# A change to a kernel

A Trainium2 kernel in Tile for eight cores. Each change is traced through the code before it is run; then its result is given, and at the end why.

## The inputs

From the reference program:

~~~python
D_MODEL = 2048
BATCH = 1
SEQ = 256
DEPTH = 1
HEAD_DIM = 64
NSA_HEADS = 16
NSA_KV_HEADS = 2
NSA_HPG = NSA_HEADS // NSA_KV_HEADS
CMP_LEN = 32
CMP_STRIDE = 16
CMP_HIDDEN = 128
SLC_BLOCK = 64
N_SELECT = 16
NSA_WINDOW = 512
FORCE_BONUS = 1e4
SWA_HEADS = 16
SWA_KV_HEADS = 2
SWA_HPG = SWA_HEADS // SWA_KV_HEADS
SWA_WINDOW = 128
REL_BUCKETS = 32
REL_EXACT = 16
REL_MAX_DIST = 2048
PEER_HEADS = 8
PEER_NKEYS = 128
PEER_EXPERTS = PEER_NKEYS * PEER_NKEYS
PEER_QDIM = 256
PEER_TOPK = 16
PEER_CHUNK = 128
Q_BLOCK = 128
NEG = -1e30
RMS_EPS = 1e-6
NSA_Q_W = NSA_HEADS * HEAD_DIM
NSA_KV_W = NSA_KV_HEADS * HEAD_DIM
NSA_GATE_W = NSA_HEADS * 3
SWA_Q_W = SWA_HEADS * HEAD_DIM
SWA_KV_W = SWA_KV_HEADS * HEAD_DIM
MIX_WIDTH = NSA_Q_W + SWA_Q_W
PROJ_SPLITS = (NSA_Q_W, NSA_KV_W, NSA_KV_W, NSA_KV_W, NSA_KV_W, NSA_KV_W, NSA_KV_W, NSA_GATE_W, SWA_Q_W, SWA_KV_W, SWA_KV_W)
PROJ_WIDTH = sum(PROJ_SPLITS)
SLC_OFFSETS = (-1, 0, 1, 2, 3)
_drawn_inputs = setup_float32
def setup_float32(seed: int = 0) -> dict:
    key = jax.random.key(0)
    ks = jax.random.split(key, 18)
    def nrm(k, shape, s):
        return jax.random.normal(k, shape, jnp.float32) * s
    return {
        'x': nrm(ks[0], (BATCH, SEQ, D_MODEL), 1.0),
        'attn_norm': 1.0 + nrm(ks[1], (DEPTH, D_MODEL), 0.02),
        'w_in': nrm(ks[2], (DEPTH, D_MODEL, PROJ_WIDTH), D_MODEL ** -0.5),
        'cmp_pos_k': nrm(ks[3], (DEPTH, CMP_LEN, HEAD_DIM), 0.1),
        'cmp_w1_k': nrm(ks[4], (DEPTH, CMP_LEN * HEAD_DIM, CMP_HIDDEN), (CMP_LEN * HEAD_DIM) ** -0.5),
        'cmp_w2_k': nrm(ks[5], (DEPTH, CMP_HIDDEN, HEAD_DIM), CMP_HIDDEN ** -0.5),
        'cmp_pos_v': nrm(ks[6], (DEPTH, CMP_LEN, HEAD_DIM), 0.1),
        'cmp_w1_v': nrm(ks[7], (DEPTH, CMP_LEN * HEAD_DIM, CMP_HIDDEN), (CMP_LEN * HEAD_DIM) ** -0.5),
        'cmp_w2_v': nrm(ks[8], (DEPTH, CMP_HIDDEN, HEAD_DIM), CMP_HIDDEN ** -0.5),
        'sinks': nrm(ks[9], (DEPTH, SWA_HEADS), 0.5),
        'w_out': nrm(ks[10], (DEPTH, MIX_WIDTH, D_MODEL), MIX_WIDTH ** -0.5),
        'ffn_norm': 1.0 + nrm(ks[11], (DEPTH, D_MODEL), 0.02),
        'peer_wq': nrm(ks[12], (DEPTH, D_MODEL, PEER_HEADS * PEER_QDIM), D_MODEL ** -0.5),
        'peer_subkeys': nrm(ks[13], (DEPTH, 2, PEER_NKEYS, PEER_QDIM // 2), (PEER_QDIM // 2) ** -0.5),
        'peer_u': nrm(ks[14], (DEPTH, PEER_EXPERTS, D_MODEL), D_MODEL ** -0.5),
        'peer_v': nrm(ks[15], (DEPTH, PEER_EXPERTS, D_MODEL), (PEER_HEADS * PEER_TOPK) ** -0.5),
        'rel_bias': nrm(ks[16], (REL_BUCKETS, NSA_HEADS + SWA_HEADS), 0.5),
        'final_norm': 1.0 + nrm(ks[17], (D_MODEL,), 0.02),
    }
def setup_float32(seed=0):
    import zlib
    import numpy as np
    out = dict(_drawn_inputs(seed))
    spreads = {}
    factors = {'attn_norm': 7.101,
     'cmp_pos_k': 8.0,
     'sinks': 21.704,
     'ffn_norm': 41.139,
     'final_norm': 8.0,
     'cmp_pos_v': 8.0}
    for name, (base, spread) in spreads.items():
        noise = np.random.default_rng([zlib.crc32(name.encode()), seed]).standard_normal(out[name].shape)
        drawn = base * np.exp(spread * noise) if base else spread * noise
        out[name] = jnp.asarray(drawn.astype(out[name].dtype))
    for name, factor in factors.items():
        out[name] = (out[name] * factor).astype(out[name].dtype)
    return out
def setup_inputs():
    return {k: jnp.asarray(v).astype(jnp.bfloat16) for k, v in setup_float32(0).items()}
~~~

## The kernel

This version passes the check below. Parts that the changes do not touch are left out, as marked.

~~~python
import math
from contextlib import ExitStack
import ml_dtypes
import numpy as np
import concourse.bass as bass
from concourse import mybir
BF = mybir.dt.bfloat16
F32 = mybir.dt.float32
U16 = mybir.dt.uint16
ACT = mybir.ActivationFunctionType
ALU = mybir.AluOpType
AX = mybir.AxisListType
# ... lines 13 to 42 left out
def kernel(tc, ins, outs):
    nc = tc.nc
    out = outs[0]
    pid = nc.partition_id()
    grp = pid // 4
    sub = pid % 4
# ... lines 49 to 55 left out
    c_bk = nc.inline_tensor(bk.astype(ml_dtypes.bfloat16), name="c_bk")
# ... lines 57 to 62 left out
    def allgather(dst, src):
        with tc.collective(replica_groups=RG, shared_outs=[dst], sems=1) as cc:
            inc = cc.remote_dma_broadcast_einops(dst, src, remote_sem=cc.sems[0], repeat="R p f -> S p R f")
            cc.wait_inc(cc.sems[0], inc, acquire=[dst])
    def alltoall(dst, src, pattern):
        with tc.collective(replica_groups=RG, shared_outs=[dst], sems=1) as cc:
            inc = cc.remote_dma_broadcast_einops(dst, src, remote_sem=cc.sems[0], rearrange=pattern)
            cc.wait_inc(cc.sems[0], inc, acquire=[dst])
    V, S, T, G, SP = nc.vector, nc.scalar, nc.tensor, nc.gpsimd, nc.sync
    with ExitStack() as top:
        top.enter_context(tc.manual_schedule())
        const = top.enter_context(tc.sbuf_pool(name="const", bufs=1))
        big = top.enter_context(tc.sbuf_pool(name="big", bufs=20))
        psG = top.enter_context(tc.psum_pool(name="psG", bufs=6))
# ... lines 77 to 84 stand in the diff
        def uload(n=1, held=False):
            for _ in range(n):
                e = ustate["load"]
                if e >= 16:
                    return
                ustate["load"] += 1
                un = big.tile([128, 2048], BF, name="un", tag="uv")
# ... lines 92 to 97 stand in the diff
                h = ustate["half"]
                if h >= 32:
                    return
                ustate["half"] += 1
                e, hb = divmod(h, 2)
                if hb == 0:
                    UT.append(big.tile([128, 16, 128], BF, name="ut", tag="uv"))
                un = un_tiles[e]
                pt = psU.tile([128, 8, 128], BF, name="ptu", tag="psU")
                for k in range(8):
                    T.transpose(pt[:, k, :], un[:, 128 * (8 * hb + k) : 128 * (8 * hb + k) + 128], idb)
                dst = UT[e][:, 8 * hb : 8 * hb + 8, :]
                if engs[i % len(engs)] == "v":
                    V.tensor_copy(dst, pt[:])
                else:
                    S.copy(dst, pt[:])
        cbt = const.tile([128, 400], BF, name="cbt")
        cft = const.tile([128, 130], F32, name="cft")
        idb = cbt[:, 0:128]
# ... lines 117 to 119 left out
        idf = cft[:, 0:128]
# ... lines 121 to 126 left out
        gfin = const.tile([128, 256], BF, name="gfin")
        skT = const.tile([128, 2, 128], F32, name="skT")
        wqp = const.tile([128, 16, 256], BF, name="wqp")
        HSt = [const.tile([128, 256 + 2 * t], F32, name=f"HS{t}") for t in range(2)]
        XG = [const.tile([128, 8, 256 + 2 * t], F32, name=f"XG{t}", tag=f"xg{t}") for t in range(2)]
        def rstd_cols(ssq, n, name):
            t = const.tile([128, n], F32, name=name + "_ms")
            V.tensor_scalar(t[:], ssq, 1.0 / 2048.0, EPS, ALU.mult, ALU.add)
            r = const.tile([128, n], F32, name=name)
            G.tensor_tensor(r[:], t[:], mhalf[:, 0:n], ALU.pow)
            return r
        with ExitStack() as mx:
            mp = mx.enter_context(tc.sbuf_pool(name="mp", bufs=1))
            wk = mx.enter_context(tc.sbuf_pool(name="wk", bufs=3))
            G.memset(mhalf[:], -0.5)
            G.memset(ones_f[:], 1.0)
            rb = mp.tile([33, 4], BF, name="rb")
            G.memset(rb[32:33, :], 1.0)
            KCs = mp.tile([64, 80], F32, name="KCs")
            G.memset(KCs[:], 0.0)
            xr = mp.tile([128, 2, 2048], BF, name="xr", tag="m8c")
            xv = ins["x"][0].rearrange("(a p) d -> p a d", p=128)
            bkt = mp.tile([33, 1024], BF, name="bkt", tag="bk")
# ... lines 150 to 158 stand in the diff
                sl = slice(512 * c, 512 * c + 512)
                SP.dma_start(out=xr[:, :, sl], in_=xv[:, :, sl])
            W = ins["w_in"][0].rearrange("(k p) c -> p k c", p=128)
            wkv = mp.tile([128, 16, 256], BF, name="wkv", tag="mka")
            wq = mp.tile([128, 16, 262], BF, name="wq")
            kcol = 960 + 256 * sub + 64 * grp + (sub // 3) * (2864 - 1792)
            for half in range(2):
                ks = slice(8 * half, 8 * half + 8)
                SP.dma_start(out=wkv[:, ks, :], in_=W[:, ks, bass.ds(kcol, 256)])
            SP.dma_start(out=cft[:], in_=c_f[:, :])
            gat32 = mp.tile([128, 16], F32, name="gat32")
            gp = psU.tile([128, 16], BF, name="gp", tag="psU")
            T.transpose(gp[:], gatn[:], idb[0:16, 0:16])
            V.tensor_copy(gat32[:], gp[:])
# ... lines 173 to 175 left out
            TBr = mp.tile([128, 4, 384], BF, name="TBr", tag="tp")
            def bias_rows():
                for kind in range(2):
                    fp = psU.tile([2, 512], F32, name="fp", tag="psU")
# ... lines 180 to 246 stand in the diff
            for a in range(2):
                T.transpose(kvp[a][:], Pk[:, a, :], idf)
            vn = Pkv[:, :, 1].rearrange("p a w q -> p a q w")
            for a in range(2):
                S.copy(KSb[:, a, 0], vn[:, a])
                V.tensor_sub(KSb[:, a, 1], vn[:, a], KSb[:, a, 0])
            V.tensor_copy(KS[0:64, 0:128], kvp[0][0:64, :])
# ... lines 254 to 282 stand in the diff
                    pt = pg([128, 128], BF, name="pt3")
                    T.transpose(pt[:], skn[:, i], idb)
                    S.copy(skT[:, i, :], pt[:])
                pt = pg([128, 2], BF, name="pt5")
                T.transpose(pt[:], gfb[:], idb[0:2, 0:2])
                V.tensor_copy(gff[:], pt[:])
                for t in range(2):
                    pt = pg([128, 256], BF, name="pt4")
                    for a in range(2):
# ... lines 292 to 339 stand in the diff
            Vt = mp.tile([128, 3, 2, 2, 64], BF, name="Vt")
            G.tensor_copy(Vt[:].rearrange("p b a h d -> p b (a h d)"), KA[:].bitcast(BF)[:, bass.ds(grp * 4 + 1, 3), 256:512])
            sg = mp.tile([128, 2, 2, 3], F32, name="sg")
            o_sb = mp.tile([128, 2, 4, 64], F32, name="o_sb")
            oS = [mp.tile([128, 2, 256], BF, name=f"oS{ab}") for ab in range(2)]
            oA = [mp.tile([128, 8, 2, 256], BF, name=f"oA{ab}", tag=("m8a", "m8b")[ab]) for ab in range(2)]
            sma = mp.tile([128, 4, 3], F32, name="sma")
            mna = mp.tile([128, 4, 3], F32, name="mna")
            cfa = mp.tile([128, 4, 3], F32, name="cfa")
            units = [(1, h, a) for h in range(2) for a in range(2)] + [(0, h, a) for h in range(2) for a in range(2)]
            st = [dict() for _ in units]
            def logits(u):
                kind, h, a = units[u]
                n = 128 * (a + 1)
                j0 = 128 * (1 - a)
                d = st[u]
                q = qT[:, 2 * kind + h, 128 * a : 128 * a + 128]
                ps = pg([128, 2, 256], name="lg")
                if kind:
                    T.matmul(ps[:, 0, 0:n], q, kT[:, 2, 0:n], start=True, stop=True)
                else:
                    T.matmul(ps[:, :, 0:n], q, kT[:, 0:2, 0:n], start=True, stop=True)
                p = wk.tile([128, 2, 256], BF, name="p")
                d["p"] = p
                bias = TB[:, 2 * kind + h, j0 : j0 + n]
                if kind:
                    mn = wk.tile([128, 1], F32, name="mnb")
                    sm = wk.tile([128, 2], F32, name="smb")
                    d["sm"] = sm
                    V.tensor_tensor_reduce(ps[:, 0, 0:n], ps[:, 0, 0:n], bias, -1.0, nsnk[:, h : h + 1], ALU.add, ALU.min, mn[:])
                    S.activation(p[:, 0, 0:n], ps[:, 0, 0:n], ACT.Exp, bias=mn[:], scale=-1.0, accum_out=sm[:, 0:1])
                    S.activation(sm[:, 1:2], nsnk[:, h : h + 1], ACT.Exp, bias=mn[:], scale=-1.0)
                else:
                    for br in range(2):
                        mn = mna[:, u - 4, 1 + br : 2 + br]
                        V.tensor_tensor_reduce(ps[:, br, 0:n], ps[:, br, 0:n], bias, -1.0, BIG, ALU.add, ALU.min, mn)
                    for br in range(2):
                        mn = mna[:, u - 4, 1 + br : 2 + br]
                        S.activation(p[:, br, 0:n], ps[:, br, 0:n], ACT.Exp, bias=mn, scale=-1.0, accum_out=sma[:, u - 4, 1 + br : 2 + br])
            def ptrans(u):
                kind, h, a = units[u]
                d = st[u]
                pt = pg([128, 2, 2, 128], BF, name="pta")
                pT = wk.tile([128, 2, 2, 128], BF, name="pTa")
                d["pT"] = pT
                nb = 1 if kind else 2
                for br in range(nb):
                    for s in range(a + 1):
                        T.transpose(pt[:, br, s, :], d["p"][:, br, 128 * s : 128 * s + 128], idb)
                cp = S.copy if (kind or a == 0) else V.tensor_copy
                cp(pT[:, 0:nb, 0 : a + 1, :], pt[:, 0:nb, 0 : a + 1, :])
            def pvm(u):
                kind, h, a = units[u]
                d = st[u]
                nb = 1 if kind else 2
                pv = pg([128, 2, 64], name="pv")
                for br in range(nb):
                    for s in range(a + 1):
                        for hl in range(2):
                            T.matmul(pv[:, br, :], d["pT"][:, br, s, :], Vt[:, 2 if kind else br, s, hl, :], start=(s == 0 and hl == 0), stop=(s == a and hl == 1))
                o = o_sb[:, a, 2 * kind + h, :]
                if kind:
                    rs = wk.tile([128, 1], F32, name="rsb")
                    V.tensor_add(rs[:], d["sm"][:, 0:1], d["sm"][:, 1:2])
                    V.reciprocal(rs[:], rs[:])
                    V.tensor_scalar(o, pv[:, 0, :], rs[:], None, ALU.mult)
                else:
# ... lines 407 to 413 stand in the diff
                for a in range(2):
                    T.transpose(po[:, 128 * a : 128 * a + 128], o_sb[:, a, 2 * ab : 2 * ab + 2, :].rearrange("p h d -> p (h d)"), idf)
                S.copy(oS[ab][:, 0, :], po[:])
                V.tensor_sub(oS[ab][:, 1, :], po[:], oS[ab][:, 0, :])
                allgather(oA[ab][:].rearrange("p r h f -> p r (h f)"), oS[ab][:].rearrange("p h f -> p (h f)"))
# ... lines 419 to 423 left out
            def compress1():
                hp = pg([128, 2, 2, 16], name="hp")
                for i in range(2):
                    for j in range(8):
                        for w in range(2):
                            T.matmul(hp[:, i], w1[:, i, j, w, :], X2[:, i, j, w], start=(j == 0 and w == 0), stop=(j == 7 and w == 1))
# ... lines 430 to 435 left out
                V.tensor_tensor(z[:], z[:], zc[:, :, 0, 15:16].to_broadcast([128, 2, 15]), ALU.add)
                V.tensor_mul(z2[:], z[:], z[:])
                V.tensor_scalar(z2[:], z2[:], 0.044715, 1.0, ALU.mult, ALU.add)
                V.tensor_mul(z2[:], z2[:], z[:])
                S.activation(z2[:], z2[:], ACT.Tanh, scale=math.sqrt(2.0 / math.pi))
                V.scalar_tensor_tensor(hh[:], z2[:], 1.0, z[:], ALU.add, ALU.mult)
                V.tensor_scalar(w2f[:, 0, :].rearrange("p (w q) -> p w q", w=2), w2[:, 0, :].rearrange("p (q w) -> p w q", w=2), 0.5, None, ALU.mult)
                V.tensor_scalar(w2f[:, 1, :], w2[:, 1, :], 0.5, None, ALU.mult)
                return hh
            def compress2(hh):
                cp = pg([64, 128], name="cp")
                T.matmul(cp[:, 0:15], w2f[:, 0, :], hh[:, 0, :], start=True, stop=True)
                T.matmul(cp[0:15, 64:128], hh[:, 1, :], w2f[:, 1, :], start=True, stop=True)
# ... lines 449 to 454 left out
            c0 = cfa[:, :, 0]
            def cmp_logits():
                V.tensor_copy(kcT[:], KC[0:64, bass.ds(grp * 4, 1), 0:15].rearrange("p o f -> p (o f)"))
                G.tensor_copy(vcc[:].rearrange("p h d -> p (h d)"), KC[:].bitcast(BF)[0:15, bass.ds(grp * 4, 1), 32:160].rearrange("p o f -> p (o f)"))
                lgc = pg([128, 4, 16], name="lgc")
                for u in range(4):
                    _, h, a = units[4 + u]
                    T.matmul(lgc[:, u, 0:15], qT[:, h, 128 * a : 128 * a + 128], kcT[:], start=True, stop=True)
                for u in range(4):
                    _, h, a = units[4 + u]
                    j0 = 31 + 128 * (1 - a)
                    V.tensor_tensor_reduce(lgc[:, u, 0:15], lgc[:, u, 0:15], TB[:, h, j0 : j0 + 225 : 16], -1.0, BIG, ALU.add, ALU.min, mna[:, u, 0:1])
                for u in range(4):
                    S.activation(pc[:, u, 0:15], lgc[:, u, 0:15], ACT.Exp, bias=mna[:, u, 0:1], scale=-1.0, accum_out=sma[:, u, 0:1])
            def cmp_trans():
                ptc = pg([16, 4, 128], BF, name="ptc")
                for u in range(4):
                    T.transpose(ptc[0:15, u, :], pc[:, u, 0:15], idb)
                S.copy(pTc[0:15], ptc[0:15])
                V.reciprocal(c0, sma[:, :, 0])
                V.tensor_mul(c0.rearrange("p (h a) -> p h a", h=2), c0.rearrange("p (h a) -> p h a", h=2), sg[:, :, :, 0].rearrange("p a h -> p h a"))
                V.tensor_scalar(c0[:, 0::2], c0[:, 0::2], rowok, None, ALU.mult)
            def cmp_pv():
                pvc = pg([128, 4, 64], name="pvc")
                for u in range(4):
                    for hl in range(2):
                        T.matmul(pvc[:, u, :], pTc[0:15, u, :], vcc[:, hl, :], start=hl == 0, stop=hl == 1)
# ... lines 482 to 522 stand in the diff
                HSv = HSt[t][:, 0:256].bitcast(BF).rearrange("p (h f) -> p h f", h=2)
                V.tensor_add(hT[:, t, :], hps[t][:], xTs[:, t, :])
                S.mul(HSv[:, 0, :], hT[:, t, :], gff[:, t : t + 1])
                V.scalar_tensor_tensor(HSv[:, 1, :], hT[:, t, :], gff[:, t : t + 1], HSv[:, 0, :], ALU.mult, ALU.subtract)
                S.activation(hsq[:, t, :], hT[:, t, :], ACT.Square)
                if t == 1:
                    sp = pg([128, 2], name="sp")
                    for a in range(2):
                        for tt in range(2):
# ... lines 532 to 537 stand in the diff
            XGv = [XG[t][:, :, 0:256].bitcast(BF).rearrange("p r (h f) -> p r h f", h=2) for t in range(2)]
            hN = fp_.tile([128, 2, 256], F32, name="hN")
            for a in range(2):
                ph = pg([128, 256], name="ph")
                for t in range(2):
                    T.transpose(ph[:, 128 * t : 128 * t + 128], hT[:, t, 128 * a : 128 * a + 128], idf)
# ... lines 544 to 550 stand in the diff
            def qmm(t, half):
                for r in range(8):
                    for hl in range(2):
                        T.matmul(qps[half][:], wqp[:, 2 * r + t, 128 * half : 128 * half + 128], XGv[t][:, r, hl, :], start=(t == 0 and r == 0 and hl == 0), stop=(t == 1 and r == 7 and hl == 1))
            qmm(0, 0)
            qmm(0, 1)
            ss2 = fp_.tile([128, 2], F32, name="ss2")
            V.tensor_reduce(ss2[:], XG[1][:, :, 256:258].rearrange("p r a -> p a r"), AX.X, ALU.add)
            rstd2 = rstd_cols(ss2[:], 2, "rstd2")
            bc = pg([128, 256], name="bc")
            qmm(1, 0)
            S.copy(qh[:, 0, :], qps[0][:])
            for a in range(2):
                dg = rk.tile([128, 128], F32, name="dg")
                V.tensor_scalar(dg[:], idf, rstd2[:, a : a + 1], None, ALU.mult)
                T.matmul(bc[:, 128 * a : 128 * a + 128], ones_f[:], dg[:], start=True, stop=True)
            qmm(1, 1)
            S.copy(qh[:, 1, :], qps[1][:])
            rbc = fp_.tile([128, 256], BF, name="rbc")
            S.copy(rbc[:], bc[:])
            XN = fp_.tile([128, 16, 256], BF, name="XN")
            XNv = XN[:].rearrange("p (r t) f -> p t r f", t=2)
            for r in range(4):
                for t in range(2):
                    V.tensor_tensor(XNv[:, t, 2 * r : 2 * r + 2], XGv[t][:, 2 * r : 2 * r + 2, 0, :], rbc[:].unsqueeze(1).to_broadcast([128, 2, 256]), ALU.mult)
            Gt = fp_.tile([128, 16, 256], BF, name="Gt")
            def hmm(e):
                Hp = pg([128, 256], name="Hp")
                for k in range(16):
                    T.matmul(Hp[:], UT[e][:, k, :], XN[:, k, :], start=k == 0, stop=k == 15)
                S.activation(Gt[:, e, :], Hp[:], ACT.Gelu_apprx_tanh)
            Vv = ins["peer_v"][0].rearrange("(e p) d -> p e d", p=128)
            VV = []
            def vload(n):
                for _ in range(n):
                    if len(VV) < 16:
                        vt = big.tile([128, 2048], BF, name="vt", tag="uv")
                        SP.dma_start(out=vt[:], in_=Vv[:, len(VV), :])
                        VV.append(vt)
            sps = {}
            def scores(a):
                sps[a] = pg([128, 256], name="sps")
                for half in range(2):
# ... lines 594 to 645 left out
            def exchange_keys(a, pk):
                kp = pg([16, 3, 128], name="kp")
                for i in range(3):
                    T.transpose(kp[:, i, :], pk[:, i, :], idf)
# ... lines 650 to 652 left out
            def onehots(a):
# ... lines 654 to 656 left out
                V.tensor_tensor(E1[a][:], E1[a][:], kb[:, 2, :].unsqueeze(1).to_broadcast([128, 128, 16]), ALU.mult)
                V.tensor_tensor(E2[a][:], io16[:], kb[:, 1, :].unsqueeze(1).to_broadcast([128, 128, 16]), ALU.is_equal)
            def gates(a):
                for g in range(4):
                    ap_ = pg([128, 4, 128], name="ap_")
                    for i in range(4):
                        T.matmul(ap_[:, i, :], E2[a][:, :, 4 * g + i], E1[a][:, :, 4 * g + i], start=True, stop=True)
                    dst = SAt[:, a, :, 4 * g : 4 * g + 4].rearrange("p e t -> p t e")
                    (V.tensor_copy if g % 2 else S.copy)(dst, ap_[:])
                alltoall(RA[a][:].rearrange("p r e t -> p r (e t)"), SAt[:, a].rearrange("p (s e) t -> p s (e t)", s=8), "R p S f -> S p R f")
            def weigh(a):
                for g in range(4):
                    es = slice(4 * g, 4 * g + 4)
                    gv = Gt[:, es, 128 * a : 128 * a + 128].rearrange("p e (r t) -> p e r t", r=8)
                    V.tensor_tensor(gv, gv, RA[a][:, :, es, :].rearrange("p r e t -> p e r t"), ALU.mult)
# ... lines 672 to 674 left out
            for e in range(16):
# ... lines 676 to 679 left out
                    onehots(0)
                    exchange_keys(1, pk1)
                if e == 12:
                    gates(0)
                    onehots(1)
# ... lines 685 to 693 stand in the diff
            FSb = fp_.tile([128, 96], F32, name="FSb")
            FSc = fp_.tile([128, 33], F32, name="FSc")
            FAa = const.tile([128, 8, 129], F32, name="FAa", tag="xg0")
            FAb = const.tile([128, 8, 96], F32, name="FAb", tag="xg1")
# ... lines 698 to 704 left out
            def vmm(u):
                a, pc_ = divmod(u, 4)
                last = u == 7
                ops = [pg([128, 4 if last else 8, 64], name="op_") for _ in range(2 if last else 1)]
                for i, op_ in enumerate(ops):
                    for e in range(16):
                        rhs = VV[e][:].rearrange("p (s c f) -> p s c f", s=8, c=4)[:, 4 * i : 4 * i + 4 if last else 8, pc_, :]
                        T.matmul(op_[:], Gt[:, e, 128 * a : 128 * a + 128], rhs, start=e == 0, stop=e == 15)
                return ops
            def vsend(u, op_):
                if len(op_) == 1:
                    S.copy(OSt[:, u], op_[0][:])
                else:
                    V.tensor_copy(OSt[:, u, 0:4], op_[0][:])
                    S.copy(OSt[:, u, 4:8], op_[1][:])
                alltoall(ORt[:, u], OSt[:, u], "R p S f -> S p R f")
            def vsum(u):
                a, pc_ = divmod(u, 4)
                y0 = y0t[:, u, :]
                V.tensor_reduce(y0, ORt[:, u].rearrange("p r f -> p f r"), AX.X, ALU.add)
                V.tensor_add(y0, y0, hN[:, a, 64 * pc_ : 64 * pc_ + 64])
                S.activation(jk[:], y0, ACT.Square, accum_out=ssp[:, a, pc_ : pc_ + 1])
# ... lines 727 to 732 left out
                V.tensor_tensor(dst.bitcast(BF), y0, gfin[:, 64 * pc_ : 64 * pc_ + 64], ALU.mult)
                if pc_ == 3:
                    fs = FSc[:, 32:33] if a else FSa[:, 128:129]
                    V.tensor_reduce(fs, ssp[:, a, :], AX.X, ALU.add)
# ... lines 737 to 740 left out
            def store(a, parts, r3):
                rows = slice(128 * a, 128 * a + 128)
                for q in range(2):
                    rs = slice(4 * q, 4 * q + 4)
                    for FA, n, off in parts:
                        src = FA[:, rs, 0 : n // 2].bitcast(BF)
# ... lines 747 to 770 left out
~~~

## The check

Each version is built for the chip and then run in the instruction-level simulator with its race detector on. The run must end, and the outputs must be finite and agree with the reference within bounds. A version can fail by a data race, a semaphore race, a deadlock, NaN or inf, wrong values, a read of memory that it has not written, or a refusal by the build. The simulator fills memory that was never written with NaN and refuses most reads of bytes that still belong to an earlier tile. Tile gives a tile its slot at its first write; tiles of one tag take their slots in the order in which the code first writes them, while other ready work may be reordered; a deadlock over slots is found when the kernel is built. The race detector takes semaphore waits and drains, with what follows from them, as order. Queue order serves between TensorE's matmuls and transposes, except in the row-tile case below; on another engine it does not order a compute instruction's write after an earlier compute instruction's read, whatever the distance. It also counts as data races, when nothing orders them, two engines on one PSUM bank and 32-partition quadrant, reads included; two matmuls from different row tiles of one tiling mode into one bank and quadrant; and two Pool instructions in which different Q7 cores both read or both write the same 16 partitions, the cores being counted from each operand's start partition. A wait on an engine's compute instruction covers its earlier compute instructions. Most reads of SBUF or PSUM bytes last written under another tensor's name are refused, padding included.

## Change 1, to the kernel above

~~~diff
--- before.py
+++ after.py
@@ -77,8 +77,11 @@
         psU = top.enter_context(tc.psum_pool(name="psU", bufs=2))
         def pg(shape, dtype=F32, name="pg"):
             return psG.tile(shape, dtype, name=name, tag="pg")
-        def hold(ap):
-            G.memset(ap, 0.0)
+        def hold(ap, after=None):
+            if after is None:
+                G.memset(ap, 0.0)
+            else:
+                G.tensor_copy(ap, after)
         Uv = ins["peer_u"][0].rearrange("(e p) d -> p e d", p=128)
         UT, un_tiles = [], {}
         ustate = {"load": 0, "half": 0}
@@ -92,6 +95,7 @@
                 un_tiles[e] = un
                 if held:
                     hold(un[0:1, 0:1])
+                    held = False
                 SP.dma_start(out=un[:], in_=Uv[:, e, :])
         def ufill(n, engs="va"):
             for i in range(n):
@@ -150,9 +154,9 @@
             gatn = mp.tile([16, 128], BF, name="gatn")
             S.dma_start(out=cbt[:], in_=c_bf[:, :])
             S.dma_start(out=gatn[:], in_=ins["attn_norm"][0].rearrange("(k p) -> k p", p=128))
-            S.dma_start(out=rb[0:32, 0:2], in_=ins["rel_bias"][:, bass.ds(pid * 2, 2)])
-            S.dma_start(out=rb[0:32, 2:4], in_=ins["rel_bias"][:, bass.ds(pid * 2 + 16, 2)])
-            S.dma_start(out=bkt[:], in_=c_bk[:, :])
+            G.dma_start(out=rb[0:32, 0:2], in_=ins["rel_bias"][:, bass.ds(pid * 2, 2)])
+            G.dma_start(out=rb[0:32, 2:4], in_=ins["rel_bias"][:, bass.ds(pid * 2 + 16, 2)])
+            G.dma_start(out=bkt[:], in_=c_bk[:, :])
             ssp0 = mp.tile([128, 2, 4], F32, name="ssp0")
             junk = [pg([128, 512], F32, name=f"junk{a}") for a in range(2)]
             for c in range(4):
@@ -180,67 +184,70 @@
                     T.matmul(fp[:], rb[:, 2 * kind : 2 * kind + 2], bkt[:, 512 * kind : 512 * kind + 512], start=True, stop=True)
                     S.copy(frs[:, kind, :], fp[:])
                 SP.dma_start(out=f_scr[:, :].rearrange("(k h) f -> h k f", h=2), in_=frs[:])
-            def wqload(half):
-                ks = slice(8 * half, 8 * half + 8)
-                SP.dma_start(out=wq[:, ks, 0:128], in_=W[:, ks, bass.ds(pid * 128, 128)])
-                SP.dma_start(out=wq[:, ks, 128:256], in_=W[:, ks, bass.ds(pid * 128 + 1840, 128)])
+            def wqload(c0, c1, col):
+                for half in range(2):
+                    ks = slice(8 * half, 8 * half + 8)
+                    SP.dma_start(out=wq[:, ks, c0:c1], in_=W[:, ks, bass.ds(col, c1 - c0)])
             xh = mp.tile([128, 16, 256], BF, name="xh", tag="m8a")
             xl = mp.tile([128, 16, 256], BF, name="xl", tag="m8b")
-            pkv = [None, None]
+            pts = []
             def xt(b):
                 pt = pg([128, 4, 256], BF, name="pt")
+                pts.append(pt)
                 for kk in range(4):
                     k = 4 * b + kk
                     for a in range(2):
                         T.transpose(pt[:, kk, 128 * a : 128 * a + 128], xr[:, a, 128 * k : 128 * k + 128], idb)
+            def xhi(b):
+                for kk in range(4):
+                    S.mul(xh[:, 4 * b + kk, :], pts[b][:, kk, :], gat32[:, 4 * b + kk : 4 * b + kk + 1])
+            def xlo(b):
+                for k in range(4 * b, 4 * b + 4):
+                    V.scalar_tensor_tensor(xl[:, k, :], pts[b][:, k - 4 * b, :], gat32[:, k : k + 1], xh[:, k, :], ALU.mult, ALU.subtract)
+            def sq(a, b):
                 sl = slice(512 * b, 512 * b + 512)
-                for kk in range(4):
-                    k = 4 * b + kk
-                    S.mul(xh[:, k, :], pt[:, kk, :], gat32[:, k : k + 1])
-                S.activation(junk[0][:], xr[:, 0, sl], ACT.Square, accum_out=ssp0[:, 0, b : b + 1])
-                V.tensor_tensor_reduce(junk[1][:], xr[:, 1, sl], xr[:, 1, sl], 1.0, 0.0, ALU.mult, ALU.add, ssp0[:, 1, b : b + 1])
-                for kk in range(4):
-                    k = 4 * b + kk
-                    V.scalar_tensor_tensor(xl[:, k, :], pt[:, kk, :], gat32[:, k : k + 1], xh[:, k, :], ALU.mult, ALU.subtract)
-            def kvproj(b):
-                for k in range(4 * b, 4 * b + 4):
-                    rhs = wkv[:, k, :].rearrange("p (i d) -> p i d", d=64)[:, 1::2, :]
+                acc = ssp0[:, a, b : b + 1]
+                if a == 0:
+                    S.activation(junk[0][:], xr[:, 0, sl], ACT.Square, accum_out=acc)
+                else:
+                    V.tensor_tensor_reduce(junk[1][:], xr[:, 1, sl], xr[:, 1, sl], 1.0, 0.0, ALU.mult, ALU.add, acc)
+            def project(ps, c0, c1, k0, k1, kv=False):
+                for k in range(k0, k1):
+                    rhs = wkv[:, k, :].rearrange("p (i d) -> p i d", d=64)[:, 1::2, :] if kv else wq[:, k, c0:c1]
                     for i, src in enumerate((xh, xl)):
                         for a in range(2):
-                            T.matmul(pkv[a][:], src[:, k, 128 * a : 128 * a + 128], rhs, start=(k == 0 and i == 0), stop=(k == 15 and i == 1))
-            xt(0)
-            xt(1)
-            xt(2)
+                            T.matmul(ps[a][:], src[:, k, 128 * a : 128 * a + 128], rhs, start=(k == 0 and i == 0), stop=(k == 15 and i == 1))
+            snk = mp.tile([128, 2], BF, name="snk")
+            wqload(134, 262, pid * 128 + 1840)
+            wqload(0, 128, pid * 128)
+            SP.dma_start(out=wq[:, :, 128:134], in_=W[:, :, bass.ds(pid * 6 + 1792, 6)])
+            SP.dma_start(out=snk[:], in_=ins["sinks"][0:1, bass.ds(pid * 2, 2)].broadcast_to([128, 2]))
+            for b in range(4):
+                xt(b)
+            sq(0, 0)
+            for b in range(3):
+                sq(1, b)
+            for b in range(4):
+                xhi(b)
+                xlo(b)
+            sq(1, 3)
+            for b in range(1, 4):
+                sq(0, b)
             bias_rows()
-            wqload(0)
             SP.dma_start(out=TBr[:], in_=bass.AP(f_scr, 0, [[1, 128], [512, 4], [1, 384]]))
-            wqload(1)
-            SP.dma_start(out=wq[:, :, 256:262], in_=W[:, :, bass.ds(pid * 6 + 1792, 6)])
-            xt(3)
             pkv = [pg([128, 2, 64], name="pkv") for _ in range(2)]
-            for b in range(4):
-                kvproj(b)
+            pqb = [pg([128, 128], name="pqb") for _ in range(2)]
+            project(pkv, 0, 0, 0, 12, True)
+            project(pqb, 134, 262, 0, 4)
+            project(pkv, 0, 0, 12, 16, True)
+            project(pqb, 134, 262, 4, 8)
             ssq = mp.tile([128, 2], F32, name="ssq")
             V.tensor_reduce(ssq[:], ssp0[:], AX.X, ALU.add)
             rstd = rstd_cols(ssq[:], 2, "rstd")
-            w1 = mp.tile([128, 2, 8, 2, 128], BF, name="w1")
-            w2 = mp.tile([128, 2, 64], BF, name="w2")
-            posn = mp.tile([8, 2, 256], BF, name="posn")
-            snk = mp.tile([128, 2], BF, name="snk")
-            skn = mp.tile([128, 2, 128], BF, name="skn")
-            gfb = mp.tile([2, 128], BF, name="gfb")
-            xs = mp.tile([128, 2, 256], BF, name="xs")
-            pq = [pg([128, 262], name="pq") for _ in range(2)]
-            def qproj(b):
-                for k in range(4 * b, 4 * b + 4):
-                    for i, src in enumerate((xh, xl)):
-                        for a in range(2):
-                            T.matmul(pq[a][:], src[:, k, 128 * a : 128 * a + 128], wq[:, k, :], start=(k == 0 and i == 0), stop=(k == 15 and i == 1))
             Pk = mp.tile([128, 2, 128], F32, name="Pk")
             Pkv = Pk[:].rearrange("p a (i w q) -> p a i w q", i=2, w=2)
             S.mul(Pkv[:, 0], pkv[0][:].rearrange("p i (q w) -> p i w q", w=2), rstd[:, 0:1])
             V.tensor_scalar(Pkv[:, 1], pkv[1][:].rearrange("p i (q w) -> p i w q", w=2), rstd[:, 1:2], None, ALU.mult)
-            qproj(0)
             KS = mp.tile([128, 256], F32, name="KS")
             KSb = KS[:, 128:256].bitcast(BF).rearrange("p (a h q w) -> p a h q w", a=2, h=2, w=2)
             kvp = [pg([128, 128], name="kvp") for _ in range(2)]
@@ -254,29 +261,28 @@
             S.copy(KS[64:128, 0:128], kvp[1][0:64, :])
             KA = mp.tile([128, 8, 256], F32, name="KA", tag="mka")
             allgather(KA[:], KS[:])
+            w1 = mp.tile([128, 2, 8, 2, 128], BF, name="w1")
+            w2 = mp.tile([128, 2, 64], BF, name="w2")
+            posn = mp.tile([8, 2, 256], BF, name="posn")
+            skn = mp.tile([128, 2, 128], BF, name="skn")
+            gfb = mp.tile([2, 128], BF, name="gfb")
+            xs = mp.tile([128, 2, 256], BF, name="xs")
             hold(posn[0:1, 0, 0:1])
             for i, s in enumerate("kv"):
                 SP.dma_start(out=posn[:, i], in_=ins["cmp_pos_" + s][0].rearrange("(j l) d -> j (l d)", l=4))
-            SP.dma_start(out=snk[:], in_=ins["sinks"][0:1, bass.ds(pid * 2, 2)].broadcast_to([128, 2]))
+            for i, s in enumerate("kv"):
+                SP.dma_start(out=w1[:, i], in_=ins["cmp_w1_" + s][0].rearrange("(j l q two) c -> (l q) j (two c)", l=4, q=32, two=2))
             for i, s in enumerate("kv"):
                 SP.dma_start(out=w2[:, i], in_=ins["cmp_w2_" + s][0])
+            uload(3)
             SP.dma_start(out=skn[:], in_=ins["peer_subkeys"][0].rearrange("s n d -> n s d"))
             SP.dma_start(out=gfb[:], in_=ins["ffn_norm"][0].rearrange("(k p) -> k p", p=128))
             SP.dma_start(out=xs[:], in_=ins["x"][0][:, bass.ds(pid * 256, 256)].rearrange("(a p) d -> p a d", p=128))
-            for i, s in enumerate("kv"):
-                SP.dma_start(out=w1[:, i], in_=ins["cmp_w1_" + s][0].rearrange("(j l q two) c -> (l q) j (two c)", l=4, q=32, two=2))
             kvhl = mp.tile([128, 2, 256], BF, name="kvhl")
             for a in range(2):
                 sl = slice(128 * a, 128 * a + 128)
                 S.copy(kvhl[:, 0, sl], kvp[a][:])
                 V.tensor_sub(kvhl[:, 1, sl], kvp[a][:], kvhl[:, 0, sl])
-            uload(4)
-            wo = mp.tile([128, 16, 256], BF, name="wo", tag="m8c")
-            SP.dma_start(out=wo[:], in_=ins["w_out"][0].rearrange("(k p) c -> p k c", p=128))
-            uload(2)
-            SP.dma_start(out=wqp[:], in_=ins["peer_wq"][0].rearrange("(k p) c -> p k c", p=128))
-            SP.dma_start(out=gfin[:], in_=ins["final_norm"][None, :].broadcast_to([128, 256]))
-            uload(2)
             xTs = mp.tile([128, 2, 256], F32, name="xTs")
             def small_transposes():
                 for i in range(2):
@@ -292,48 +298,50 @@
                         T.transpose(pt[:, 128 * a : 128 * a + 128], xs[:, a, 128 * t : 128 * t + 128], idb)
                     S.copy(xTs[:, t, :], pt[:])
             X2 = mp.tile([128, 2, 8, 2, 2, 16], BF, name="X2", tag="x2")
-            pp = psU.tile([128, 2, 2, 8], BF, name="pp", tag="psU")
-            for i in range(2):
-                for w in range(2):
-                    T.transpose(pp[:, i, w, :], posn[:, i, w::2], idb[0:8, 0:8])
             G.memset(X2[:, :, :, :, 1, 15], 0.0)
-            V.tensor_copy(X2[:, :, :, :, 0, 15], pp[:].rearrange("p i w j -> p i j w"))
-            for i in range(2):
-                for w in range(2):
-                    for l in range(4):
-                        b0 = kvhl[64 * i + 32 * w : 64 * i + 32 * w + 32, :, l:256]
-                        src = bass.AP(b0.tensor, b0.offset, [b0.ap[0], [4, 8], [256, 2], [16, 15]])
-                        (S.copy if l == 3 else V.tensor_copy)(X2[32 * l : 32 * l + 32, i, :, w, :, 0:15], src)
-            qproj(1)
-            small_transposes()
-            qproj(2)
-            qproj(3)
+            def taps():
+                for i in range(2):
+                    for w in range(2):
+                        for l in range(4):
+                            b0 = kvhl[64 * i + 32 * w : 64 * i + 32 * w + 32, :, l:256]
+                            src = bass.AP(b0.tensor, b0.offset, [b0.ap[0], [4, 8], [256, 2], [16, 15]])
+                            (S.copy if l == 3 else V.tensor_copy)(X2[32 * l : 32 * l + 32, i, :, w, :, 0:15], src)
+                pp = psU.tile([128, 2, 2, 8], BF, name="pp", tag="psU")
+                for i in range(2):
+                    for w in range(2):
+                        T.transpose(pp[:, i, w, :], posn[:, i, w::2], idb[0:8, 0:8])
+                V.tensor_copy(X2[:, :, :, :, 0, 15], pp[:].rearrange("p i w j -> p i j w"))
+            project(pqb, 134, 262, 8, 16)
+            nsnk = mp.tile([128, 2], F32, name="nsnk")
+            V.tensor_scalar(nsnk[:], snk[:], -1.0, None, ALU.mult)
+            rs8 = mp.tile([128, 2], F32, name="rs8")
+            V.tensor_scalar(rs8[:], rstd[:], 0.125, None, ALU.mult)
+            Pq = mp.tile([128, 2, 2, 128], F32, name="Pq")
+            Pqv = Pq[:].rearrange("p a b (h w q) -> p a b h w q", h=2, w=2)
+            qT = mp.tile([64, 4, 256], F32, name="qT")
+            def qscale(ab, pq):
+                for a in range(2):
+                    src = pq[a][:, 0:128].rearrange("p (h q w) -> p h w q", q=32, w=2)
+                    if a:
+                        S.mul(Pqv[:, a, ab], src, rs8[:, a : a + 1])
+                    else:
+                        V.tensor_scalar(Pqv[:, a, ab], src, rs8[:, a : a + 1], None, ALU.mult)
+            def qtrans(ab):
+                for a in range(2):
+                    qp = pg([128, 128], name="qp")
+                    T.transpose(qp[:], Pq[:, a, ab, :], idf)
+                    for i in range(2):
+                        (S.copy if a else V.tensor_copy)(qT[:, 2 * ab + i, 128 * a : 128 * a + 128], qp[64 * i : 64 * i + 64, :])
             TB = mp.tile([128, 4, 384], BF, name="TB")
+            qscale(1, pqb)
             for c in range(3):
                 tbp = pg([128, 512], name="tbp")
                 T.matmul(tbp[:], flip, TBr[:].rearrange("p h j -> p (h j)")[:, 512 * c : 512 * c + 512], start=True, stop=True)
-                (S.copy if c % 2 else V.tensor_copy)(TB[:].rearrange("p h j -> p (h j)")[:, 512 * c : 512 * c + 512], tbp[:])
-            nsnk = mp.tile([128, 2], F32, name="nsnk")
-            V.tensor_scalar(nsnk[:], snk[:], -1.0, None, ALU.mult)
-            Pq = mp.tile([128, 2, 2, 128], F32, name="Pq", tag="tp")
-            Pqv = Pq[:].rearrange("p a b (h w q) -> p a (b h) w q", h=2, w=2)
-            gz = mp.tile([128, 2, 6], F32, name="gz")
-            for a in range(2):
-                src = pq[a][:, 0:256].rearrange("p (h q w) -> p h w q", q=32, w=2)
-                if a:
-                    S.mul(Pqv[:, a], src, rs8[:, a : a + 1])
-                else:
-                    rs8 = mp.tile([128, 2], F32, name="rs8")
-                    V.tensor_scalar(rs8[:], rstd[:], 0.125, None, ALU.mult)
-                    V.tensor_scalar(Pqv[:, a], src, rs8[:, a : a + 1], None, ALU.mult)
-                V.tensor_scalar(gz[:, a, :], pq[a][:, 256:262], rstd[:, a : a + 1], 0.5, ALU.mult, ALU.mult)
-            qT = mp.tile([64, 4, 256], F32, name="qT")
-            for ab in (1, 0):
-                qp = pg([128, 256], name="qp")
-                for a in range(2):
-                    T.transpose(qp[:, 128 * a : 128 * a + 128], Pq[:, a, ab, :], idf)
-                for i in range(2):
-                    (V.tensor_copy if ab else S.copy)(qT[:, 2 * ab + i, :], qp[64 * i : 64 * i + 64, :])
+                (V.tensor_copy if c == 1 else S.copy)(TB[:].rearrange("p h j -> p (h j)")[:, 512 * c : 512 * c + 512], tbp[:])
+            pqa = [pg([128, 134], name="pqa") for _ in range(2)]
+            project(pqa, 0, 134, 0, 6)
+            qtrans(1)
+            project(pqa, 0, 134, 6, 16)
             kT = mp.tile([64, 3, 256], F32, name="kT", tag="bk")
             V.tensor_copy(kT[:, :, 0:128], KA[0:64, bass.ds(grp * 4 + 1, 3), 0:128])
             S.copy(kT[:, :, 128:256], KA[64:128, bass.ds(grp * 4 + 1, 3), 0:128])
@@ -407,7 +415,7 @@
                     c = cfa[:, u - 4, 1:3]
                     V.reciprocal(c, sma[:, u - 4, 1:3])
                     V.tensor_mul(c, c, sg[:, a, h, 1:3])
-                    V.tensor_scalar(o, pv[:, 0, :], c[:, 0:1], None, ALU.mult)
+                    V.scalar_tensor_tensor(o, pv[:, 0, :], c[:, 0:1], o, ALU.mult, ALU.add)
                     V.scalar_tensor_tensor(o, pv[:, 1, :], c[:, 1:2], o, ALU.mult, ALU.add)
             def send_o(ab):
                 po = pg([128, 256], name="po")
@@ -482,41 +490,65 @@
                 for u in range(4):
                     _, h, a = units[4 + u]
                     o = o_sb[:, a, h, :]
-                    V.scalar_tensor_tensor(o, pvc[:, u, :], cfa[:, u, 0:1], o, ALU.mult, ALU.add)
+                    V.tensor_scalar(o, pvc[:, u, :], cfa[:, u, 0:1], None, ALU.mult)
             logits(0)
+            logits(1)
+            gz = mp.tile([128, 2, 6], F32, name="gz")
+            qscale(0, pqa)
+            for a in range(2):
+                V.tensor_scalar(gz[:, a, :], pqa[a][:, 128:134], rstd[:, a : a + 1], 0.5, ALU.mult, ALU.mult)
+            ptrans(0)
+            qtrans(0)
+            logits(2)
+            taps()
+            ptrans(1)
+            pvm(0)
+            logits(3)
             hh = compress1()
-            logits(1)
+            ptrans(2)
+            pvm(1)
+            logits(4)
             compress2(hh)
+            wo = mp.tile([128, 16, 256], BF, name="wo", tag="m8c")
+            hold(wo[0:1, 0, 0:1])
+            SP.dma_start(out=wo[:], in_=ins["w_out"][0].rearrange("(k p) c -> p k c", p=128))
+            uload(2)
             gt = mp.tile([128, 2, 6], F32, name="gt")
             S.activation(gt[:], gz[:], ACT.Tanh)
             V.tensor_scalar(sg[:].rearrange("p a h g -> p a (h g)"), gt[:], 0.5, 0.5, ALU.mult, ALU.add)
-            for u in range(2, 8):
-                logits(u)
-                ptrans(u - 2)
-                if u >= 3:
-                    pvm(u - 3)
-                if u == 7:
-                    send_o(1)
-                ufill(2, "av")
-                uload(1)
+            ptrans(3)
+            pvm(2)
+            logits(5)
+            pvm(3)
+            send_o(1)
+            uload(2, True)
+            ptrans(4)
+            logits(6)
+            cmp_logits()
+            ptrans(5)
+            logits(7)
+            cmp_trans()
             ptrans(6)
+            cmp_pv()
+            pvm(4)
             pvm(5)
-            cmp_logits()
             ptrans(7)
             pvm(6)
-            cmp_trans()
+            small_transposes()
             pvm(7)
-            cmp_pv()
             send_o(0)
             hps = [pg([128, 256], name="hps") for _ in range(2)]
             def hproj(ab, t):
                 for r in range(8):
                     for hl in range(2):
                         T.matmul(hps[t][:], wo[:, 8 * ab + r, 128 * t : 128 * t + 128], oA[ab][:, r, hl, :], start=(ab == 1 and r == 0 and hl == 0), stop=(ab == 0 and r == 7 and hl == 1))
+            hold(wqp[0:1, 0, 0:1])
+            SP.dma_start(out=wqp[:], in_=ins["peer_wq"][0].rearrange("(k p) c -> p k c", p=128))
+            SP.dma_start(out=gfin[:], in_=ins["final_norm"][None, :].broadcast_to([128, 256]))
+            uload(3)
             hproj(1, 0)
             hproj(1, 1)
-            ufill(2)
-            uload(4)
+            ufill(4)
             hsq = mp.tile([128, 2, 256], F32, name="hsq", tag="x2")
             for t in range(2):
                 hproj(0, t)
@@ -532,6 +564,9 @@
                             T.matmul(sp[:, a : a + 1], hsq[:, tt, 128 * a : 128 * a + 128], onec, start=tt == 0, stop=tt == 1)
                     V.tensor_copy(HSt[1][:, 256:258], sp[:])
                 allgather(XG[t][:], HSt[t][:])
+                if t == 0:
+                    uload(1, True)
+                    ufill(3)
         with ExitStack() as fx:
             fp_ = fx.enter_context(tc.sbuf_pool(name="ffn", bufs=1))
             rk = fx.enter_context(tc.sbuf_pool(name="rk", bufs=2))
@@ -544,7 +579,8 @@
                 S.copy(hN[:, a, :], ph[:])
             io16 = fp_.tile([128, 128, 16], BF, name="io16")
             V.tensor_copy(io16[:], iota128.unsqueeze(2).to_broadcast([128, 128, 16]))
-            ufill(6)
+            ufill(8)
+            uload(1, True)
             uload(16)
             qh = fp_.tile([128, 2, 256], F32, name="qh")
             qps = [pg([128, 256], name="qp2") for _ in range(2)]
@@ -685,9 +721,9 @@
                 if e == 15:
                     gates(1)
                 while ustate["half"] < min(32, 2 * e + 6):
-                    ufill(1, "a" if e % 2 else "v")
+                    ufill(1, "a")
                 hmm(e)
-                vload(1)
+                vload(1 if e < 12 else 2)
             vload(16)
             weigh(0)
             FSa = fp_.tile([128, 129], F32, name="FSa")
~~~

### Trace

1. Hunks in order.
 - `hold` gains an unused `after`; `uload` holds only its first tile.
 - `rb`/`bkt` loads move from S to G.
 - `wqload` takes columns. `xt` splits into `xt`/`xhi`/`xlo`/`sq`, and `project` replaces `kvproj`/`qproj`. `wq` is re-laid as q-NSA 0:128, gates 128:134, q-SWA 134:262. PSUM `pq` becomes `pqb` (128 columns) and `pqa` (134).
 - `w1`, `posn` and others are declared later; `wo`, `wqp` and `gfin` move down.
 - `taps()` wraps the X2 fill. `Pq` loses tag "tp". `qscale`/`qtrans` are added.
 - `cmp_pv` now writes `o_sb` and `pvm` accumulates.
 - The attention order, the `ufill`/`uload` counts (tag "uv", 20 slots) and the `vload` pace change.

2. G loads. `G.memset(rb[32:33, :], 1.0)` writes partition 32; the DMAs write partitions 0 to 31, so the bytes are disjoint. All are plain same-dtype copies, legal from GpSimd. `bass.ds(pid * 2, 2)` needs an index on G; G already runs `bass.ds(grp * 4 + 1, 3)`. `bkt` is read only by `bias_rows`, after its write in code order.

3. Columns of W. The NSA q starts at 0, six K/V widths of 128 follow, so gates start at 1024+768=1792 and SWA q at 1792+48=1840. `wqload(134, 262, pid * 128 + 1840)`, `wqload(0, 128, pid * 128)` and the 6-column DMA to 128:134 match. Together 0:128, 128:134 and 134:262 cover all 262 columns, so `wq` has no unwritten byte. `gz` reads `pqa[a][:, 128:134]`, the gates.

4. PSUM tag "pg", 6 slots, by first write. `pt0..pt3` take four. `sq(0, 0)` first writes `junk[0]` and `sq(1, 0)` `junk[1]`: six. Could `pkv` deadlock? It needs `pt0` and `pt1`, whose last readers `xlo(0)` and `xlo(1)` stand earlier in code and wait on nothing later. `pqb` takes `pt2`/`pt3`. `kvp` takes the junk slots after `sq(1, 3)` and `sq(0, 3)`. All four `sq` trips for each a precede the reduce of `ssp0`, so all eight cells are written.

5. Bank sharing in the x phase. `xhi(b)` on S and `xlo(b)` on V read one `pts[b]` bank. `xlo` also reads `xh[:, k, :]`, and Tile serializes a same-bank pair of two engines within a tensor, so the Trainium skill's rule on bank and quadrant is met. `junk[0]` is S only, `junk[1]` V only.

6. Interleaved groups: `pkv` 0..12, `pqb` 0..4, `pkv` 12..16, `pqb` 4..8, then 8..16. Each of the four tiles has its own bank, and `start` is set only at k=0, i=0. The Trainium skill's PSUM page says a first matmul clears only its own bank's bits, so the open groups do not disturb one another.

7. Later "pg" trips. `qscale(1, pqb)` stands before the three `tbp`, whose copies follow each matmul. `pqa` then holds two banks across `qtrans(1)`, `logits(0)` and `logits(1)`; two `qp` are consumed at once and two `lg` make four. `qscale(0, pqa)` and `gz` free `pqa` before `ptrans(0)`. Afterwards each tile's readers precede the next demand, save for pairs such as `hps`, `qps` and `sps`, each holding two. No cycle appears. `qtrans` has each `qp` read by one engine only, S for a=1 and V for a=0. S and V both read `pqa[1]` (`S.mul`, then `gz`); same-tensor tracking orders them.

8. Attention order. `logits(0..3)` use `qT[:, 2:4]`, written by `qtrans(1)`. `logits(4)` uses `qT[:, 0:2]`, written by `qtrans(0)` earlier. `nsnk`, `TB` and `kT` all precede `logits(0)`. `sg` is written before `cmp_trans` and before `pvm(4)`.

9. `wk` with 3 buffers. Tag `smb`: units 0, 1, 2 are live at `logits(2)`; `pvm(0)` precedes `logits(3)`. Tag `p`: `ptrans(4)` comes before `logits(6)` and `ptrans(5)` before `logits(7)`, so at most two or three live. Tag `pTa`: `ptrans(4)`, `ptrans(5)`, `ptrans(6)` run before `pvm(4)`, three live; is the third free? `pvm(3)` released pT3 before `ptrans(4)`. `pvm(4)` and `pvm(5)` precede `ptrans(7)`. It fits exactly.

10. `o_sb`. `V.scalar_tensor_tensor(o, pv[:, 0, :], c[:, 0:1], o, ...)` reads `o`; is it written? For kind 0, `cmp_pv` writes all four (a, h) by `tensor_scalar`, and it stands before `pvm(4)`. Kind 1 writes its own slices 2:4. Each sum has the same three terms. One PSUM and one SBUF tensor input are legal for V. `cfa[:, u, 0:1]` comes from `cmp_trans`, before `cmp_pv`.

11. `taps`, `compress1`, `small_transposes`. `kvhl` and `posn` are written earlier; X2 column 15 is filled by the G memset and the `pp` copy, both before `compress1`. `w1` and `w2` loads precede. `xTs` and `gff` come from `small_transposes()` before the `HSv` lines read them. `hsq` on tag "x2" follows `compress1`'s reads.

12. `wo` on "m8c" replaces `xr`, whose last readers are `sq` and `xt`; the `hold` memset takes the slot and the DMA overwrites all bytes. `wqp` and `posn` holds touch fresh tiles. The collectives keep the order KA, KC, oA1, oA0, XG0, XG1; `oA` on "m8a"/"m8b" follows the last `project`, which reads `xh`/`xl`.

13. Tag "uv". Loads 3+2+2+3 give un0..un9; `ufill(4)` makes UT0, UT1 (12). `uload(1, True)` gives un10; `ufill(3)` does halves 4..6, UT2 and UT3 (15). `ufill(8)` does halves 7..14, UT4..UT7, needing un3..un7, all loaded (19). un11 is the twentieth. un12..un15 reuse slots of un0..un6, fully transposed by half 13. Loop start: un7..un15 and UT0..UT7, 17 live.
 - e=0: half 15 already exceeds 6; UT0 is full; VV0 has room.
 - e=5: half 15 done, un8..un15 remain, with UT5..UT7 and VV0..VV4: 16.
 - e=12: half reaches 30; un15, UT12..UT14 and 12 VV: 16, then two VV.
 - e=13: halves 30, 31 make UT15; un15, UT13..UT15 and 14 VV: 18, then two more VV reach 16.
 `hmm(e)` always has both halves. No slot wait points forward.

14. Space. `Pq` leaving "tp" adds 2*2*128*4=2048 bytes per partition in `mp`. Several tiles of that pool lie in left-out lines, so the total cannot be formed; the growth is small.

15. Forecast: no fault was found. The riskiest new access is `pvm` reading `o` before its own write, closed by `cmp_pv()` ahead of `pvm(4)`; next is the three-deep `pTa`, closed by `pvm(3)` ahead of `ptrans(4)`. The remaining risk is the 2048 bytes of step 14. The version is expected to pass.

Verdict before the run: it passes the check (chance of passing: 77 in 100).

### Result

The version passed the check.

## Why change 1 passed

A near version deadlocked:

~~~text
concourse.bass_interp.DeadlockException: Deadlock detected!
Tile ptu_1604 (needed by I-1605, InstMatmult from kernel.py::112) is waiting for a slot of tag 'psU' of pool 'psU' (bufs=2); all of that tag's slots are held by ptu_1561, ptu_1571.
Tile ut_1560 (needed by I-1570, InstTensorCopy from kernel.py::117) is waiting for a slot of tag 'uv' of pool 'big' (bufs=20); all of that tag's slots are held by un_1028, un_1196, un_1199, un_1201, un_1203, un_1205, un_927, ut_1185, vt_1380, vt_1382, vt_1402, vt_1404, vt_1424, vt_1426, vt_1446, vt_1448, vt_1468, vt_1470, vt_1556, vt_1558.
[cut]
~~~

From that version to this one:

~~~diff
--- before.py
+++ after.py
@@ -724,5 +724,5 @@
                     ufill(1, "a")
                 hmm(e)
-                vload(2)
+                vload(1 if e < 12 else 2)
             vload(16)
             weigh(0)
~~~

The place where the near version failed is tag `uv`, 20 slots shared by `un`, `ut` and `vt`, with every `vt` live until `vmm`, after the loop. `vload(1 if e < 12 else 2)` keeps it right. When trip e=6 writes UT8, even with un8 not yet released, un8 to un15 (8), UT6, UT7 and VV0 to VV5 (6) make 16, so UT8 has a slot. The doubling begins at e=12, when only un15 is left untransposed: e=13 peaks at 18.

The near version's `vload(2)` asks for 12 `vt` by the end of e=5, ahead of UT8 in code order. The message lists exactly that: 7 `un`, `ut_1185` and 12 `vt`, which is 20. Likely they are un9 to un15 and UT7, with `ut_1560` being UT8. Its copy I-1570 cannot get a slot, so `ptu_1561` and `ptu_1571` stay held and `ptu_1604` cannot start. The transposes that would release the next `un` wait behind it, as does the next `hmm`, and the `vt` go only later: a cycle found at build.

The deciding rule, stated under The check and borne out by the message, is that a tile takes its slot at first write, in code order within a tag. The kernel before the change had `vload(1)` throughout, which loads still more slowly.

On a chip. No chip run of this version is shown, and a pass in the simulator leaves that open.

The trace in hindsight. Step 13 decided it: 17 live at loop start, 16 at e=5, 16 at e=12 and 18 at e=13 all recount correctly. Step 15 ranks the `o` read and the three-deep `pTa` as riskiest, though the near run shows `uv` to be at least as delicate; step 13 had already closed it. The pass settles step 14's open doubt: the extra 2048 bytes fit. Step 12's place for the KC gather rested on left-out lines.

To carry over. When a change speeds up prefetch into a tag shared with tiles still to be produced, count the live slots trip by trip at each first write, including tiles that are freed only after the loop. Delay the faster loading until the producers' remaining tiles are nearly gone.
